# A change to a kernel

A Trainium2 kernel in raw Bass. Each change is traced through the code before it is run; then its result is given, and at the end why.

## The inputs

From the reference program:

~~~python
D_MODEL = 1024
BATCH = 1
SEQ = 1024
DEPTH = 1
HEAD_DIM = 64
ATTN_HEADS = 8
ATTN_KV_HEADS = 2
ATTN_GROUP = ATTN_HEADS // ATTN_KV_HEADS
WINDOW = 128
ATTN_WIDTH = ATTN_HEADS * HEAD_DIM
ATTN_KV_WIDTH = ATTN_KV_HEADS * HEAD_DIM
RET_HEADS = 4
RET_HEAD_DIM = 128
RET_WIDTH = RET_HEADS * RET_HEAD_DIM
RET_CHUNK = 128
PEER_HEADS = 8
PEER_N_KEYS = 128
PEER_N_EXPERTS = PEER_N_KEYS * PEER_N_KEYS
PEER_QUERY_DIM = 256
PEER_HALF_DIM = PEER_QUERY_DIM // 2
PEER_TOPK = 16
PEER_BLOCK = 128
DEEPNORM_ALPHA = (2 * DEPTH) ** 0.25
DEEPNORM_BETA = (8 * DEPTH) ** -0.25
LN_EPS = 1e-5
GN_EPS = 1e-5
IN_SPLITS = (ATTN_WIDTH, ATTN_KV_WIDTH, ATTN_KV_WIDTH, RET_WIDTH, RET_WIDTH, RET_WIDTH, RET_WIDTH, D_MODEL, D_MODEL)
IN_WIDTH = sum(IN_SPLITS)
V_COLUMN_GROUPS = (2, 5)
kernel_name = "hybrid_swa_retention_peer_deepnorm"
_drawn_inputs = setup_inputs
def setup_inputs(seed: int = 0) -> dict:
    key = jax.random.key(seed)
    ks = jax.random.split(key, 16)
    f32 = jnp.float32
    def normal(k, shape, scale):
        return jax.random.normal(k, shape, f32) * scale
    col_scale = np.concatenate([np.full((w,), DEEPNORM_BETA if i in V_COLUMN_GROUPS else 1.0, np.float32)
                                for i, w in enumerate(IN_SPLITS)])
    return {
        "x": normal(ks[0], (BATCH, SEQ, D_MODEL), 1.0),
        "w_in": normal(ks[1], (DEPTH, D_MODEL, IN_WIDTH), D_MODEL ** -0.5) * jnp.asarray(col_scale),
        "attn_sinks": normal(ks[2], (DEPTH, ATTN_HEADS), 0.5),
        "ret_gn_gain": 1.0 + normal(ks[3], (DEPTH, RET_WIDTH), 0.02),
        "w_attn_branch": normal(ks[4], (DEPTH, ATTN_WIDTH, D_MODEL), DEEPNORM_BETA * ATTN_WIDTH ** -0.5),
        "w_ret_branch": normal(ks[5], (DEPTH, RET_WIDTH, D_MODEL), DEEPNORM_BETA * RET_WIDTH ** -0.5),
        "w_out": normal(ks[6], (DEPTH, D_MODEL, D_MODEL), DEEPNORM_BETA * D_MODEL ** -0.5),
        "ln_mix_gain": 1.0 + normal(ks[7], (DEPTH, D_MODEL), 0.02),
        "ln_mix_bias": normal(ks[8], (DEPTH, D_MODEL), 0.02),
        "w_peer_query": normal(ks[9], (DEPTH, D_MODEL, PEER_HEADS * PEER_QUERY_DIM), D_MODEL ** -0.5),
        "peer_sub_keys": normal(ks[10], (DEPTH, 2, PEER_N_KEYS, PEER_HALF_DIM), PEER_HALF_DIM ** -0.5),
        "peer_down": normal(ks[11], (DEPTH, PEER_N_EXPERTS, D_MODEL), D_MODEL ** -0.5),
        "peer_up": normal(ks[12], (DEPTH, PEER_N_EXPERTS, D_MODEL), DEEPNORM_BETA),
        "ln_ffn_gain": 1.0 + normal(ks[13], (DEPTH, D_MODEL), 0.02),
        "ln_ffn_bias": normal(ks[14], (DEPTH, D_MODEL), 0.02),
    }
def setup_inputs(seed=0):
    import zlib
    import numpy as np
    out = dict(_drawn_inputs(seed))
    spreads = {}
    factors = {'attn_sinks': 4.683, 'ret_gn_gain': 5.16, 'ln_ffn_gain': 2.741, 'ln_ffn_bias': 2.873}
    for name, (base, spread) in spreads.items():
        noise = np.random.default_rng([zlib.crc32(name.encode()), seed]).standard_normal(out[name].shape)
        drawn = base * np.exp(spread * noise) if base else spread * noise
        out[name] = __import__('jax').numpy.asarray(drawn.astype(out[name].dtype))
    for name, factor in factors.items():
        out[name] = (out[name] * factor).astype(out[name].dtype)
    return out
~~~

## The kernel

This version passes the check below. Parts that the changes do not touch are left out, as marked.

~~~python
from contextlib import ExitStack
import concourse.bass as bass
import numpy as np
from concourse import mybir
F32 = mybir.dt.float32
U32 = mybir.dt.uint32
ALU = mybir.AluOpType
ACT = mybir.ActivationFunctionType
AX = mybir.AxisListType.X
P = 128
D = 1024
KD = D // P
S = 1024
TILES = 2
NT = TILES * P
BLOCKS = S // NT
HD, KVH, GROUP = 64, 2, 4
AH = KVH * GROUP
RH = 4
PH, TOPK, NK = 8, 16, 128
SLOTS = PH * TOPK
ALPHA = float(2.0 ** 0.25)
EPS = 1e-5
FAR = 1.0e30
LOWEST = -3.0e38
RING = 10
PAIR = 2
GROUPS = TILES * SLOTS // PAIR
TGROUPS = SLOTS // PAIR
DEPTH = 4
_ROUNDS = -(-GROUPS // (RING // PAIR))
_SHORT = _ROUNDS * (RING // PAIR) - GROUPS
PLACE = [j for r in range(_ROUNDS) for j in range(RING // PAIR - ((r + 1) * _SHORT // _ROUNDS > r * _SHORT // _ROUNDS))]
WRING = 2
KEPT = 3
BANKS = 4
QUARTER = SLOTS // 4
PARTS = (
    [("kv",), ("qa", 0), ("qa", 1), ("scores", 0, 0), ("probs", 0, 0), ("qr", 0),
     ("turn", 0, 0), ("scores", 0, 1), ("probs", 0, 1), ("qr", 1), ("pv", 0, 0), ("turn", 0, 1), ("scores", 1, 0),
     ("probs", 1, 0), ("kr", 0), ("pv", 0, 1), ("turn", 1, 0), ("scores", 1, 1), ("probs", 1, 1), ("kr", 1),
     ("pv", 1, 0), ("turn", 1, 1), ("vr", 0), ("pv", 1, 1), ("vr", 1),
     ("gr", 0), ("ret_scores", 0), ("gr", 1), ("ret_out", 0), ("ret_scores", 1), ("gate", 0),
     ("ret_turn", 0), ("ret_out", 1), ("gate", 1), ("ret_turn", 1)]
    + [p for m in range(0, KD, 2)
       for p in ([("gate", m), ("gate", m + 1)] if m else []) + [("branch", m), ("branch", m + 1)]]
    + [("out", n) for n in range(4)] + [("norm", 0), ("norm", 1), ("x1turn", 0), ("x1turn", 1)]
    + [p for h in range(PH) for p in [("query", h), ("halves", h)] + ([("pick", 0, h // 2)] if h % 2 else [])]
    + [("softmax", 0), ("gates", 0), ("publish",)]
)
TAIL = tuple([p for h in range(PH) for p in [("rank", h)] + ([("pick", 1, h // 2)] if h % 2 else [])] + [("softmax", 1), ("gates", 1)])
HEAD = 5
TAIL_AT = [HEAD + 2 * n for n in range(len(TAIL))]
TAIL_END = TAIL_AT[-1] + 1
AHEAD = 3
MIX_END = GROUPS - 7
_LONG = ("halves", "kv", "qa", "qr", "kr", "vr", "gr", "gate", "out", "query", "scores", "ret_out", "norm")
EFFORT = np.cumsum([4 if p[0] in _LONG else 2 for p in PARTS]).tolist()
PAIRS = [p for p in PARTS if p[0] in ("kv", "qa", "qr", "kr", "vr", "gr", "gate", "out", "query")
         or (p[0] == "branch" and p[1] % 2 == 0)]
PAIR_AT = {p: n for n, p in enumerate(PAIRS)}
for _m in range(1, KD, 2):
    PAIR_AT[("branch", _m)] = PAIR_AT[("branch", _m - 1)]
USES = []
for _p in PARTS:
    _n = {"scores": 2, "turn": 2, "ret_scores": 2, "ret_out": 2, "x1turn": 2, "norm": 0, "rank": 0, "pick": 0, "softmax": 0, "gates": 0, "probs": 0, "publish": 0}
    USES += [(*_p, i) for i in range(_n.get(_p[0], 1))]
USE_AT = {u: n for n, u in enumerate(USES)}
STREAM = PAIRS[KEPT:]
LAST_USE = [USE_AT[(p[0], p[1] + 1, 0) if p[0] == "branch" else (*p, 0)] for p in STREAM]
BANK_USES = [len(range(b, len(USES), BANKS)) for b in range(BANKS)]
BUF_PAIRS = [len(range(b, len(STREAM), WRING)) for b in range(WRING)]
C_IDENT, C_DIST, C_RMASK, C_QDEC, C_KDEC, C_IOTA, C_END = np.cumsum([0, P, 2 * P, RH * P, RH * P, RH, TOPK]).tolist()
R_MG, R_MB, R_FG, R_FB, R_GN, R_SINK, R_END = np.cumsum([0, D, D, D, D, RH * P, AH]).tolist()
def log_gammas():
    return np.log1p(-(2.0 ** (-5.0 - np.arange(RH, dtype=np.float32)))).astype(np.float32)
def constants():
    c = np.zeros((P, C_END), np.float32)
    c[:, C_IDENT:C_DIST] = np.eye(P)
    dist = (np.arange(P)[:, None] + P) - np.arange(2 * P)[None, :]
    c[:, C_DIST:C_RMASK] = np.where((dist >= 0) & (dist < P), dist, FAR)
    lg = log_gammas()
    pos = np.arange(P, dtype=np.float32)
    for h in range(RH):
        diff = pos[None, :] - pos[:, None]
        c[:, C_RMASK + h * P:C_RMASK + (h + 1) * P] = np.where(diff >= 0, np.exp(np.maximum(diff, 0) * lg[h]), 0)
        c[:, C_QDEC + h * P:C_QDEC + (h + 1) * P] = np.exp((pos + 1) * lg[h])[None, :]
        c[:, C_KDEC + h] = np.exp((P - 1 - pos) * lg[h])
    c[:, C_IOTA:C_END] = np.arange(TOPK)[None, :]
    return c
def build(nc, xT_d, xn_d, w_d, keys_d, const_d, par_d, rows_d, out_d):
    slopes = [float(2.0 ** (-8.0 * (h + 1) / AH)) for h in range(AH)]
    chunk_decay = [float(np.exp(np.float32(P) * g)) for g in log_gammas()]
    with ExitStack() as ctx:
        def sb(name, shape, dt=F32):
            return ctx.enter_context(nc.sbuf_tensor(name, shape, dt))
        def sem(name):
            return ctx.enter_context(nc.semaphore(name))
        ps = ctx.enter_context(nc.psum_tensor("ps", [P, 8, 512], F32))
        acc = ps[:, BANKS:8, :].rearrange("p (t a) b -> p t (a b)", t=TILES)
        const = sb("const", [P, C_END])
        ident = const[:, C_IDENT:C_DIST]
        dist = const[:, C_DIST:C_RMASK]
        rmask = const[:, C_RMASK:C_QDEC]
        qdec = const[:, C_QDEC:C_KDEC].rearrange("p (h i) -> p h i", h=RH)
        kdec = const[:, C_KDEC:C_IOTA]
        iota = const[:, C_IOTA:C_END]
        par = sb("par", [P, R_END])
        keys = sb("keys", [P, 2, NK])
        weights = sb("weights", [P, WRING, 2, KD, P])
        kept_weights = sb("kept_weights", [P, KEPT, 2, KD, P])
        rows = sb("rows", [P, RING, 2, D])
        xT = sb("xT", [P, KD, NT])
        x1n = sb("x1n", [P, TILES, D])
        qrT = x1n[:, 0, :].rearrange("p (h n) -> p h n", h=RH)
        krT = x1n[:, 1, :].rearrange("p (h n) -> p h n", h=RH)
        kT = sb("kT", [P, 3, P])
        v = sb("v", [P, 3, P])
        vr = sb("vr", [P, TILES, RH * P])
        pick8k = sb("pick8k", [P, 2, D])
        probs = pick8k[:, 0, :].rearrange("p (j s) -> p j s", j=GROUP)
        probsT = pick8k[:, 1, :].rearrange("p (k n) -> p k n", k=2)
        cand = pick8k[:, 0, 0:2 * TOPK * TOPK].rearrange("p (h c) -> p h c", h=2)
        attnT = sb("attnT", [P, GROUP, NT])
        gates = pick8k[:, 0, :].rearrange("p (i a n) -> p i a n", i=2, a=2)
        retT = pick8k[:, 1, :].rearrange("p (h n) -> p h n", h=RH)
        maskedT = sb("maskedT", [P, RH * P])
        ret = sb("ret", [P, RH * P])
        state = sb("state", [P, RH * P])
        merged = sb("merged", [P, KD, NT])
        qd = merged[:, 0:2, :].rearrange("p a b -> p (a b)").rearrange("p (h i) -> p h i", h=RH)
        kd = merged[:, 2:GROUP, :].rearrange("p a b -> p (a b)")
        qT = merged[:, 0:GROUP, :]
# ... lines 134 to 137 left out
        small = sb("small", [P, 32])
        stats = sb("stats", [P, RH, 6])
        mv = sb("mv", [P, RH, 2])
        rstd = sb("rstd", [P, RH])
        variance = sb("variance", [P, RH])
        roottmp = sb("roottmp", [P, RH])
        rest = vr[:, 0, :].rearrange("p (a c) -> p a c", a=2)
        val = maskedT[:, 0:2 * SLOTS].rearrange("p (a h k) -> p a h k", a=2, h=PH)
        idx = maskedT[:, 2 * SLOTS:].bitcast(U32).rearrange("p (a h k) -> p a h k", a=2, h=PH)
        topv = ret[:, 0:SLOTS].rearrange("p (h k) -> p h k", h=PH)
        topp = ret[:, SLOTS:2 * SLOTS].bitcast(U32)
        part_e, posu, posf, idxf = (ret[:, 2 * SLOTS + i * 2 * QUARTER:2 * SLOTS + (i + 1) * 2 * QUARTER].rearrange(
            "p (a s) -> p a s", a=2) for i in range(4))
        posu = posu.bitcast(U32)
        gsum = sb("gsum", [P, 2, PH])
        expert = sb("expert", [P, TILES, SLOTS], U32)
        gate = sb("gate", [P, TILES, SLOTS])
        x1 = sb("x1", [P, TILES, D])
        hdot = sb("hdot", [P, DEPTH, PAIR])
        hact = sb("hact", [P, DEPTH, PAIR])
        diag = sb("diag", [P, 2, PAIR, P])
        fstats = sb("fstats", [P, 2, 6])
        fmv = sb("fmv", [P, 2])
        frstd = sb("frstd", [P, 1])
        const_landed, par_landed, keys_landed = sem("const_landed"), sem("par_landed"), sem("keys_landed")
        landed = [sem(f"weights_landed{b}") for b in range(WRING)]
        kept_landed = [sem(f"kept_weights_landed{n}") for n in range(KEPT)]
        xT_landed, xn_landed = sem("xT_landed"), sem("xn_landed")
        bank_full = sem("bank_full")
        emptied = [sem(f"bank_emptied{b}") for b in range(BANKS)]
        state_zeroed = sem("state_zeroed")
        max_ready, exp_done, probs_ready = sem("max_ready"), sem("exp_done"), sem("probs_ready")
        scores_kept = sem("scores_kept")
        qd_ready, ret_ready, x1_ready = sem("qd_ready"), sem("ret_ready"), sem("x1_ready")
        gdiff_ready, gexp_done = sem("gdiff_ready"), sem("gate_exp_done")
        swish_tanh = sem("swish_tanh")
        mix_step, fin_step = sem("mix_step"), sem("fin_step")
        experts_published = sem("experts_published")
        published = sem("published")
        gathered = [sem(f"gathered{b}") for b in range(RING)]
        dots_done, gelu_done, gated, diag_ready = sem("dots_done"), sem("gelu_done"), sem("gated"), sem("diag_ready")
        up_done, acc_read = sem("up_done"), sem("acc_read")
        out_ready, stored = sem("out_ready"), sem("stored")
        passed = [sem("vector_passed"), sem("pool_passed")]
        pool_engine = nc.gpsimd
        def at(b, per, n):
            return b * per + n
        def started(b):
            return not isinstance(b, int) or b > 0
        def filled(b, *use):
            return at(b, len(USES), USE_AT[use] + 1)
        def bank_no(*use):
            return USE_AT[use] % BANKS
        def bank_of(*use):
            return ps[:, bank_no(*use), :]
        def free(b, *use):
            return at(b, BANK_USES[bank_no(*use)], USE_AT[use] // BANKS + 1)
        def stands(b, *uses, before=None):
            last = {bank_no(*u): u for u in sorted(uses, key=USE_AT.get)}
            return [(emptied[n], free(b, *u) + 1) for n, u in last.items() if before is None or n != bank_no(*before)]
        def buffer(g, i):
            return PLACE[g] * PAIR + i
        def arrived(b, g):
            return at(b, 16 * PLACE.count(PLACE[g]), 16 * PLACE[:g + 1].count(PLACE[g]))
        def used_before(b, g):
            n = max([m for m in range(g) if PLACE[m] == PLACE[g]], default=None)
            if n is None:
                return at(b, GROUPS, max(m for m in range(GROUPS) if PLACE[m] == PLACE[g]) + 1 - GROUPS) if started(b) else None
            return at(b, GROUPS, n + 1)
        def settle(eng):
            eng.sem_inc(passed[eng is pool_engine], 1)
        def spread(g, mix, done, ahead=False):
            share = EFFORT[-1] * (g - TAIL_END + 1) / (MIX_END - TAIL_END)
            goal = sum(effort <= share for effort in EFFORT)
            if ahead:
                goal = max(goal, min(AHEAD, g - TAIL_END + AHEAD + 1))
            while done[0] < goal:
                next(mix)
                done[0] += 1
        block = ctx.enter_context(nc.Block())
        @block.sync
        def _(sp):
            def loads(b):
                if started(b):
                    sp.wait_ge(bank_full, at(b, len(USES), 0))
                sp.dma_start(xT[:, :, :], xT_d[bass.ds(b, 1)].rearrange("b p k n -> (b p) k n")).then_inc(xT_landed, 16)
                if isinstance(b, int):
                    for n in range(KEPT):
                        sp.dma_start(kept_weights[:, n].rearrange("p u k c -> p (u k c)"), w_d[n]).then_inc(kept_landed[n], 16)
                        if n == 0:
                            sp.dma_start(const[:, :], const_d).then_inc(const_landed, 16)
                for n, pair in enumerate(STREAM):
                    if n >= WRING:
                        sp.wait_ge(bank_full, at(b, len(USES), LAST_USE[n - WRING] + 1))
                    elif started(b):
                        last = max(m for m in range(len(STREAM)) if m % WRING == n)
                        sp.wait_ge(bank_full, at(b - 1, len(USES), LAST_USE[last] + 1))
                    sp.dma_start(weights[:, n % WRING].rearrange("p u k c -> p (u k c)"),
                                 w_d[KEPT + n]).then_inc(landed[n % WRING], 16)
                    if isinstance(b, int) and n == WRING - 1:
                        sp.dma_start(par[:, :], par_d).then_inc(par_landed, 16)
                        sp.dma_start(keys[:, :, :], keys_d).then_inc(keys_landed, 16)
                    if pair == ("gate", 5):
                        sp.wait_ge(bank_full, filled(b, "ret_turn", 1, 0))
                        sp.dma_start(x1n[:, :, :],
                                     xn_d[bass.ds(b, 1)].rearrange("b p t d -> (b p) t d")).then_inc(xn_landed, 16)
            loads(0)
            with sp.Fori(1, BLOCKS) as b:
                loads(b)
        @block.gpsimd
        def _(pool):
            def gathers(b):
                for g in range(GROUPS):
                    t, s0 = g // TGROUPS, (g % TGROUPS) * PAIR
                    if g % TGROUPS == 0:
                        pool.wait_ge(experts_published, at(b, TILES, t + 1))
                    if used_before(b, g) is not None:
                        pool.wait_ge(up_done, used_before(b, g))
                        settle(pool)
                    for i in range(PAIR):
                        buf = buffer(g, i)
                        pool.indirect_dma_start(
                            out=rows[:, buf].rearrange("p a d -> p (a d)"), out_offset=None, in_=rows_d,
                            in_offset=bass.IndirectOffsetOnAxis(ap=expert[:, t, s0 + i:s0 + i + 1], axis=0),
                        ).then_inc(gathered[buf], 16)
            gathers(0)
            with pool.Fori(1, BLOCKS) as b:
                gathers(b)
        @block.scalar
        def _(act):
            def copy(out, use, b, scale=1.0, part=None):
                act.wait_ge(bank_full, filled(b, *use))
                bank = bank_of(*use)
                act.activation(out, bank if part is None else bank[part], ACT.Copy, scale=scale).then_inc(emptied[bank_no(*use)], 1)
            def mixer(b, parts=PARTS):
                for part in parts:
                    kind, *pos = part
                    if kind == "qa":
                        i = pos[0]
                        if i == 0 and started(b):
                            act.wait_ge(published, at(b, TILES, 0))
                        copy(qT[:, 2 * i:2 * i + 2, :].rearrange("p j n -> p (j n)"), (*part, 0), b, HD ** -0.5)
                    elif kind in ("qr", "kr"):
                        i = pos[0]
                        to = qrT if kind == "qr" else krT
                        copy(to[:, 2 * i:2 * i + 2, :].rearrange("p j n -> p (j n)"), (*part, 0), b,
                             P ** -0.5 if kind == "qr" else 1.0)
                    elif kind == "scores":
                        c, h = pos
                        n = c * KVH + h
                        lo = P if isinstance(b, int) and b == 0 and c == 0 else 0
                        act.wait_ge(max_ready, at(b, 2 * KVH, n + 1))
                        for j in range(GROUP):
# ... lines 291 to 297 left out
                    elif kind == "pv":
                        c, h = pos
                        half = slice(HD * h, HD * h + HD)
                        act.wait_ge(bank_full, filled(b, *part, 0))
                        bank = bank_of(*part, 0)
                        act.activation(attnT[half, :, c * P:c * P + P],
                                             bank[half].rearrange("p (j n) -> p j n", j=GROUP), ACT.Copy, scale=0.5).then_inc(emptied[bank_no(*part, 0)], 1)
                    elif kind in ("gr", "gate"):
                        n = pos[0]
                        act.wait_ge(bank_full, filled(b, *part, 0))
                        bank = bank_of(*part, 0)
                        if kind == "gate":
                            for bank_emptied, turn in stands(b, ("branch", n - 2, 0) if n >= 2 else ("gr", n, 0)):
                                act.wait_ge(bank_emptied, turn)
                        elif started(b):
                            for bank_emptied, turn in stands(b - 1, ("branch", KD - 2 + n, 0)):
                                act.wait_ge(bank_emptied, turn)
                        ins = act.activation(gates[:, n % 2].rearrange("p a n -> p (a n)"), bank, ACT.Tanh, scale=0.5)
                        if kind == "gate":
                            ins.then_inc(emptied[bank_no(*part, 0)], 1)
                        else:
                            ins.then_inc(swish_tanh, 1)
                    elif kind == "ret_turn":
                        c = pos[0]
                        act.wait_ge(bank_full, filled(b, *part, 0))
                        bank = bank_of(*part, 0)
                        act.activation(retT[:, :, c * P:c * P + P],
                                             bank.rearrange("p (h n) -> p h n", h=RH), ACT.Copy, scale=0.25).then_inc(emptied[bank_no(*part, 0)], 1)
                    elif kind == "x1turn":
                        t = pos[0]
                        for i in range(2):
                            act.wait_ge(bank_full, filled(b, *part, i))
                            bank = bank_of(*part, i)
                            act.activation(xT[:, 4 * i:4 * i + 4, t * P:t * P + P],
                                                 bank.rearrange("p (k n) -> p k n", k=4), ACT.Copy).then_inc(emptied[bank_no(*part, i)], 1)
                    elif kind == "halves":
                        h = pos[0]
                        act.wait_ge(bank_full, filled(b, *part, 0))
                        bank = bank_of(*part, 0)
                        act.activation(kept_scores[:, h].rearrange("p a n -> p (a n)"), bank[:, 2 * NK:], ACT.Copy).then_inc(scores_kept, 1)
                    elif kind == "query":
                        copy(queryT[:, :, :].rearrange("p a n -> p (a n)"), (*part, 0), b)
                    elif kind == "softmax":
                        t = pos[0]
                        act.wait_ge(gdiff_ready, at(b, TILES, t + 1))
                        act.activation(topv[:, :, :], topv[:, :, :], ACT.Exp).then_inc(gexp_done, 1)
                    yield
            def weigh(b, g):
                t, s0 = g // TGROUPS, (g % TGROUPS) * PAIR
                act.wait_ge(dots_done, at(b, GROUPS, g + 1))
                act.activation(hact[:, g % DEPTH, :], hdot[:, g % DEPTH, :], ACT.Gelu).then_inc(gelu_done, 1)
                act.wait_ge(gelu_done, at(b, GROUPS, g + 1))
                for i in range(PAIR):
                    ins = act.activation(hact[:, g % DEPTH, i:i + 1], hact[:, g % DEPTH, i:i + 1], ACT.Copy,
                                         scale=gate[:, t, s0 + i:s0 + i + 1])
                ins.then_inc(gated, 1)
                act.wait_ge(gated, at(b, GROUPS, g + 1))
                if g > 1 or started(b):
                    act.wait_ge(up_done, at(b, GROUPS, g - 1))
                for i in range(PAIR):
                    ins = act.activation(diag[:, g % 2, i, :], ident, ACT.Copy, scale=hact[:, g % DEPTH, i:i + 1])
                ins.then_inc(diag_ready, 1)
            def head(b):
                for g in range(HEAD):
                    weigh(b, g)
                if started(b):
                    store(b - 1, 1)
            def body(b, mix):
                done = [0]
                tail = mixer(b, TAIL)
                for g in range(HEAD, GROUPS):
                    weigh(b, g)
                    if g in TAIL_AT:
                        next(tail)
                    if mix:
                        spread(g - 1, mix, done)
                    if g == TGROUPS + 13:
                        store(b, 0)
            def store(b, t):
                act.wait_ge(out_ready, at(b, TILES, t + 1))
                act.dma_start(out_d[bass.ds(b, 1), t].rearrange("b p d -> (b p) d"), x1[:, t, :]).then_inc(stored, 16)
            act.wait_ge(const_landed, 16)
            for _ in mixer(0):
                pass
            head(0)
            with act.Fori(0, BLOCKS - 1) as b:
                body(b, mixer(b + 1))
                head(b + 1)
            body(BLOCKS - 1, None)
            store(BLOCKS - 1, 1)
            act.wait_ge(stored, 16 * TILES * BLOCKS)
        @block.tensor
        def _(pe):
            def mixer(b, parts=PARTS):
                for part in parts:
                    kind, *pos = part
                    if part in PAIR_AT:
                        n = PAIR_AT[part] - KEPT
                        if n < 0:
                            if isinstance(b, int):
                                pe.wait_ge(kept_landed[n + KEPT], 16)
                            w = kept_weights[:, n + KEPT]
                        else:
                            if kind != "branch" or pos[0] % 2 == 0:
                                pe.wait_ge(landed[n % WRING], at(b, 16 * BUF_PAIRS[n % WRING], 16 * (n // WRING + 1)))
                            w = weights[:, n % WRING]
                    if part == ("kv",):
                        pe.wait_ge(xT_landed, at(b, 16, 16))
                    if isinstance(b, int) and part == ("turn", 0, 0):
                        pe.wait_ge(const_landed, 16)
                    if isinstance(b, int) and part == ("halves", 0):
                        pe.wait_ge(keys_landed, 16)
                    last = None
                    if kind in ("qa", "qr", "kr", "gate", "query", "kv", "vr", "gr"):
                        if part == ("query", 0):
                            for bank_emptied, turn in stands(b, *(("x1turn", t, i) for t in range(TILES) for i in range(2)), before=(*part, 0)):
                                pe.wait_ge(bank_emptied, turn)
                        pe.wait_ge(emptied[bank_no(*part, 0)], free(b, *part, 0))
                        bank = bank_of(*part, 0)
                        for u in range(2):
                            if kind in ("vr", "gr") or (kind == "kv" and u == 1):
                                for t in range(TILES):
                                    at_col = TILES + t if kind == "kv" else t * 2 + u
                                    o = bank[:, at_col * P:(at_col + 1) * P]
                                    for k in range(KD):
                                        last = pe.matmul(o, xT[:, k, t * P:t * P + P], w[:, u, k, :],
                                                         start=k == 0, stop=k == KD - 1)
                            else:
                                for k in range(KD):
                                    last = pe.matmul(bank[:, u * NT:u * NT + NT], w[:, u, k, :], xT[:, k, :],
                                                     start=k == 0, stop=k == KD - 1)
                        last.then_inc(bank_full, 1)
                    elif kind == "scores":
                        c, h = pos
                        if part == ("scores", 0, 0):
                            for bank_emptied, turn in stands(b, ("kv", 0), ("qa", 0, 0), ("qa", 1, 0), before=(*part, 0)):
                                pe.wait_ge(bank_emptied, turn)
                        half = slice(HD * h, HD * h + HD)
                        for i in range(2):
                            pe.wait_ge(emptied[bank_no(*part, i)], free(b, *part, i))
                            bank = bank_of(*part, i)
                            for j in range(2):
                                last = pe.matmul(bank[:, j * NT:(j + 1) * NT], qT[half, 2 * i + j, c * P:c * P + P],
                                                 kT[half, c:c + 2, :].rearrange("p a n -> p (a n)"),
                                                 start=True, stop=True)
                            last.then_inc(bank_full, 1)
                    elif kind == "turn":
                        c, h = pos
                        pe.wait_ge(probs_ready, at(b, 2 * KVH, c * KVH + h + 1))
                        for k in range(2):
                            pe.wait_ge(emptied[bank_no(*part, k)], free(b, *part, k))
# ... lines 449 to 463 left out
                    elif kind == "ret_scores":
                        c = pos[0]
                        if c == 0:
                            for bank_emptied, turn in stands(b, *((m, i, 0) for m in ("qr", "kr") for i in range(2)), before=(*part, 0)):
                                pe.wait_ge(bank_emptied, turn)
                        tok = slice(c * P, c * P + P)
# ... lines 470 to 479 left out
                        last.then_inc(bank_full, 1)
                    elif kind == "ret_out":
                        c = pos[0]
                        if isinstance(b, int) and c == 0:
                            pe.wait_ge(state_zeroed, 1)
                        for bank_emptied, turn in stands(b, *((("vr", 0, 0), ("vr", 1, 0)) if c == 0 else (("ret_out", 0, 1),)), ("ret_scores", c, 0), ("ret_scores", c, 1), before=(*part, 0)):
                            pe.wait_ge(bank_emptied, turn)
                        pe.wait_ge(qd_ready, at(b, TILES, c + 1))
                        pe.wait_ge(emptied[bank_no(*part, 0)], free(b, *part, 0))
                        bank = bank_of(*part, 0)
                        for h in range(RH):
                            o = slice(h * P, h * P + P)
                            pe.matmul(bank[:, o], maskedT[:, o], vr[:, c, o], start=True, stop=False)
                            last = pe.matmul(bank[:, o], qd[:, h, :], state[:, o], start=False, stop=True)
                        last.then_inc(bank_full, 1)
                        pe.wait_ge(emptied[bank_no(*part, 1)], free(b, *part, 1))
                        bank = bank_of(*part, 1)
                        for h in range(RH):
                            o = slice(h * P, h * P + P)
                            last = pe.matmul(bank[:, o], kd[:, o], vr[:, c, o], start=True, stop=True)
                        last.then_inc(bank_full, 1)
                    elif kind == "ret_turn":
# ... lines 502 to 507 left out
                        last.then_inc(bank_full, 1)
                    elif kind == "branch":
                        m = pos[0]
                        if m == 0:
# ... lines 512 to 520 left out
                    elif kind == "out":
                        if pos[0] == 0:
                            for bank_emptied, turn in stands(b, *(("branch", m, 0) for m in range(KD)), before=(*part, 0)):
                                pe.wait_ge(bank_emptied, turn)
                        pe.wait_ge(emptied[bank_no(*part, 0)], free(b, *part, 0))
# ... lines 526 to 533 left out
                    elif kind == "x1turn":
                        t = pos[0]
                        pe.wait_ge(x1_ready, at(b, TILES, t + 1))
                        for i in range(2):
# ... lines 538 to 542 left out
                            last.then_inc(bank_full, 1)
                    elif kind == "halves":
                        h = pos[0]
                        for bank_emptied, turn in stands(b, ("query", h, 0), before=(*part, 0)):
                            pe.wait_ge(bank_emptied, turn)
                        pe.wait_ge(emptied[bank_no(*part, 0)], free(b, *part, 0))
# ... lines 549 to 556 left out
            def up(b, g):
                t, s0 = g // TGROUPS, (g % TGROUPS) * PAIR
                if g % TGROUPS == 0 and started(b):
                    pe.wait_ge(acc_read, at(b, TILES, t - 1))
                pe.wait_ge(diag_ready, at(b, GROUPS, g + 1))
                for i in range(PAIR):
                    buf = buffer(g, i)
                    for n in range(2):
                        last = pe.matmul(acc[:, t, n * 512:n * 512 + 512], diag[:, g % 2, i, :],
                                         rows[:, buf, 1, n * 512:n * 512 + 512],
                                         start=s0 + i == 0, stop=s0 + i == SLOTS - 1, skip_group_check=True)
                last.then_inc(up_done, 1)
            def head(b):
                if started(b):
                    up(b - 1, GROUPS - 1)
                for g in range(HEAD - 1):
                    up(b, g)
            def body(b, mix):
                done = [0]
                for g in range(HEAD, GROUPS):
                    if mix:
                        spread(g, mix, done, ahead=True)
                    up(b, g - 1)
            for _ in mixer(0):
# ... lines 581 to 588 left out
        def _(dve):
            def mixer(b, parts=PARTS):
                chain = 0 if parts is PARTS else MIX_STEPS
                def count():
                    nonlocal chain
                    chain += 1
                    return at(b, MIX_STEPS + TAIL_STEPS, chain)
                def top16(vals, ids, src, scratch):
                    dve.max(vals[:, 0:8], src).then_inc(mix_step, 1)
                    dve.wait_ge(mix_step, count())
                    settle(dve)
                    dve.max_index(ids[:, 0:8], vals[:, 0:8], src)
                    dve.match_replace(scratch, vals[:, 0:8], src, LOWEST).then_inc(mix_step, 1)
                    dve.wait_ge(mix_step, count())
                    settle(dve)
                    dve.max(vals[:, 8:16], scratch).then_inc(mix_step, 1)
                    dve.wait_ge(mix_step, count())
                    settle(dve)
                    return dve.max_index(ids[:, 8:16], vals[:, 8:16], scratch)
                def combine(h):
                    sums = cand[:, h % 2, :]
                    dve.tensor_tensor(sums.rearrange("p (i j) -> p i j", i=TOPK),
                                      val[:, 0, h].unsqueeze(2).to_broadcast([P, TOPK, TOPK]),
                                      val[:, 1, h].unsqueeze(1).to_broadcast([P, TOPK, TOPK]), ALU.add).then_inc(mix_step, 1)
                    dve.wait_ge(mix_step, count())
                    settle(dve)
                    top16(topv[:, h, :], topp[:, h * TOPK:(h + 1) * TOPK], sums, rest[:, 0, :]).then_inc(mix_step, 1)
                    dve.wait_ge(mix_step, count())
                    settle(dve)
                for part in parts:
                    kind, *pos = part
                    first = isinstance(b, int) and b == 0
                    if kind == "kv":
                        dve.wait_ge(bank_full, filled(b, *part, 0))
                        bank = bank_of(*part, 0)
# ... lines 624 to 627 left out
                        dve.tensor_copy(v[:, 1:3, :].rearrange("p a n -> p (a n)"), bank[:, NT:]).then_inc(emptied[bank_no(*part, 0)], 1)
                    elif kind == "scores":
                        c, h = pos
                        lo = P if first and c == 0 else 0
                        if first and (c, h) == (0, 0):
                            dve.wait_ge(const_landed, 16)
# ... lines 634 to 642 left out
                        for bank_emptied, turn in stands(b, (*part, 0), (*part, 1)):
                            dve.wait_ge(bank_emptied, turn)
                        dve.tensor_reduce(small[:, 0:4], probs[:, :, lo:], AX, ALU.max).then_inc(mix_step, 1)
                        dve.wait_ge(mix_step, count())
                        sinks = par[:, R_SINK + h * GROUP:R_SINK + (h + 1) * GROUP]
                        dve.tensor_tensor(small[:, 0:4], small[:, 0:4], sinks, ALU.max).then_inc(mix_step, 1)
                        dve.wait_ge(mix_step, count())
                        dve.tensor_scalar(small[:, 4:8], small[:, 0:4], -1.0, None, ALU.mult)
                        dve.tensor_tensor(small[:, 8:12], sinks, small[:, 0:4], ALU.subtract).then_inc(max_ready, 1)
                    elif kind == "probs":
                        c, h = pos
                        lo = P if first and c == 0 else 0
                        dve.wait_ge(exp_done, at(b, 2 * KVH, c * KVH + h + 1))
                        dve.tensor_tensor(small[:, 20:24], small[:, 12:16], small[:, 16:20], ALU.add).then_inc(mix_step, 1)
# ... lines 657 to 662 left out
                        ins.then_inc(probs_ready, 1)
                    elif kind == "vr":
                        i = pos[0]
                        dve.wait_ge(bank_full, filled(b, *part, 0))
                        bank = bank_of(*part, 0)
                        dve.tensor_copy(vr[:, :, i * NT:i * NT + NT],
                                              bank.rearrange("p (t n) -> p t n", t=TILES)).then_inc(emptied[bank_no(*part, 0)], 1)
                    elif kind == "gr":
                        i = pos[0]
                        dve.wait_ge(bank_full, filled(b, *part, 0))
# ... lines 673 to 682 left out
                    elif kind == "ret_scores":
# ... lines 684 to 689 left out
                        dve.tensor_tensor(kd[:, :].rearrange("p (h n) -> p h n", h=RH),
                                                bank.rearrange("p (h n) -> p h n", h=RH),
                                                kdec.unsqueeze(2).to_broadcast([P, RH, P]), ALU.mult).then_inc(emptied[bank_no(*part, 1)], 1)
                        for bank_emptied, turn in stands(b, ("qr", 0, 0), ("qr", 1, 0)):
                            dve.wait_ge(bank_emptied, turn)
                        dve.tensor_tensor(qd[:, :, :], qrT[:, :, c * P:c * P + P], qdec, ALU.mult).then_inc(qd_ready, 1)
                    elif kind == "ret_out":
                        c = pos[0]
                        dve.wait_ge(bank_full, filled(b, *part, 0))
# ... lines 699 to 714 left out
                        ins.then_inc(emptied[bank_no(*part, 0)], 1)
                        for bank_emptied, turn in stands(b, (*part, 0), ("gr", 0, 0), ("gr", 1, 0)):
                            dve.wait_ge(bank_emptied, turn)
                        dve.tensor_tensor(ret[:, :], ret[:, :], swish[:, c, :], ALU.mult).then_inc(ret_ready, 1)
# ... lines 719 to 724 left out
                        ins.then_inc(emptied[bank_no(*part, 1)], 1)
                    elif kind == "branch":
                        m = pos[0]
                        dve.wait_ge(bank_full, filled(b, *part, 0))
                        bank = bank_of(*part, 0)
                        g = gates[:, m % 2].rearrange("p a n -> p (a n)")
                        for bank_emptied, turn in stands(b, ("gate", m, 0)):
                            dve.wait_ge(bank_emptied, turn)
                        dve.scalar_tensor_tensor(out=g, in0=g, scalar=1.0, in1=bank,
# ... lines 734 to 737 left out
                    elif kind == "out":
# ... lines 739 to 744 left out
                        dve.scalar_tensor_tensor(out=to, in0=to, scalar=ALPHA,
                                                       in1=bank.rearrange("p (t n) -> p t n", t=TILES),
                                                       op0=ALU.mult, op1=ALU.add).then_inc(emptied[bank_no(*part, 0)], 1)
                    elif kind == "norm":
                        t = pos[0]
                        if t == 0:
# ... lines 751 to 770 left out
                        dve.tensor_tensor(x1n[:, t, :], x1n[:, t, :], par[:, R_MB:R_FG], ALU.add).then_inc(x1_ready, 1)
                    elif kind == "halves":
                        h = pos[0]
                        dve.wait_ge(scores_kept, at(b, PH, h + 1))
# ... lines 775 to 781 left out
                    elif kind == "rank":
# ... lines 783 to 786 left out
                        combine(h)
                    elif kind == "pick":
                        t, q = pos
                        slots = slice(q * QUARTER, (q + 1) * QUARTER)
# ... lines 791 to 816 left out
                    elif kind == "gates":
# ... lines 818 to 823 left out
                        if started(b):
                            dve.wait_ge(diag_ready, at(b - 1, GROUPS, TGROUPS * (t + 1)))
                        dve.tensor_tensor(gate[:, t, :].rearrange("p (h k) -> p h k", h=PH), topv[:, :, :],
                                               gsum[:, 1, :].unsqueeze(2).to_broadcast([P, PH, TOPK]), ALU.mult).then_inc(mix_step, 1)
                        dve.wait_ge(mix_step, count())
                    elif kind == "publish":
                        publish(b, 0)
                    if part == parts[-1]:
                        assert chain == (MIX_STEPS if parts is PARTS else MIX_STEPS + TAIL_STEPS), chain
                    yield
            def inverse_root(step, count, out, var, tmp):
# ... lines 835 to 847 left out
            def publish(b, t):
                if started(b):
                    dve.wait_ge(stored, at(b - 1, 16 * TILES, 16 * (t + 1)))
                dve.tensor_copy(x1[:, t, :], x1n[:, t, :]).then_inc(published, 1)
            def finish(b, t):
                n, out = 0, x1[:, t, :]
                def count():
                    nonlocal n
                    n += 1
                    return at(b, FIN_STEPS * TILES, FIN_STEPS * t + n)
# ... lines 858 to 878 left out
            MIX_STEPS, TAIL_STEPS, FIN_STEPS = 188, 112, 16
            def dots(b, g):
                t = g // TGROUPS
                if g % TGROUPS == 0:
                    dve.wait_ge(published, at(b, TILES, t + 1))
                if g >= DEPTH or started(b):
                    dve.wait_ge(gelu_done, at(b, GROUPS, g - DEPTH + 1))
                for i in range(PAIR):
                    buf = buffer(g, i)
                    dve.wait_ge(gathered[buf], arrived(b, g))
                    ins = dve.tensor_tensor_reduce(rows[:, buf, 0, :], rows[:, buf, 0, :], x1[:, t, :], 1.0, 0.0,
                                                   ALU.mult, ALU.add, hdot[:, g % DEPTH, i:i + 1])
                ins.then_inc(dots_done, 1)
            def head(b):
                output = finish(b - 1, 1) if started(b) else None
                for g in range(HEAD):
                    dots(b, g)
                    if output and 2 <= g <= 4:
                        next(output)
            def body(b, mix):
                done = [0]
                tail = mixer(b, TAIL)
                output = finish(b, 0)
                for g in range(HEAD, GROUPS):
                    dots(b, g)
                    if g in TAIL_AT:
                        next(tail)
                    if g == TAIL_END:
                        publish(b, 1)
                    if mix:
                        spread(g - 1, mix, done)
                    if g in (TGROUPS + 6, TGROUPS + 8, TGROUPS + 10):
                        next(output)
# ... lines 912 to 928 left out
def kernel(**inputs):
# ... lines 930 to 934 left out
    x = a["x"][0]
    splits = _np.cumsum([0, AH * HD, KVH * HD, KVH * HD, RH * P, RH * P, RH * P, RH * P, D, D])
    qa, ka, va, qr, kr, vr, gr, ga, gb = (a["w_in"][0][:, splits[i]:splits[i + 1]] for i in range(9))
    def unit(w):
        return w.reshape(-1, P, P).transpose(1, 0, 2)
    heads = _np.concatenate([_np.r_[j * HD:(j + 1) * HD, (j + GROUP) * HD:(j + GROUP + 1) * HD] for j in range(GROUP)])
    qa = qa[:, heads]
    wa, wr = a["w_attn_branch"][0][heads], a["w_ret_branch"][0]
    wo, wq = a["w_out"][0], a["w_peer_query"][0]
    def col(w, n):
        return unit(w[:, n * P:(n + 1) * P])
    def pair(p):
        kind, i = p[0], p[1] if len(p) > 1 else 0
        if kind == "kv":
            return col(ka, 0), col(va, 0)
        if kind == "gate":
            return col(ga, i), col(gb, i)
        if kind == "branch":
            return tuple(_np.concatenate([col(wa, m), col(wr, m)], axis=1) for m in (i, i + 1))
        w = {"qa": qa, "qr": qr, "kr": kr, "vr": vr, "gr": gr, "out": wo, "query": wq}[kind]
        return col(w, 2 * i), col(w, 2 * i + 1)
    weights = _np.stack([_np.stack(pair(p), axis=1).reshape(P, 2 * D) for p in PAIRS])
# ... lines 957 to 969 left out
    args = [nc.dram_tensor(k, v.shape, _mybir.dt.from_np(v.dtype), kind="ExternalInput").ap()
            for k, v in arrays.items()]
    out = nc.dram_tensor("out_dram", (BLOCKS, TILES, P, D), F32, kind="ExternalOutput").ap()
# ... lines 973 to 976 left out
~~~

## The check

Each version is built for the chip and then run in the instruction-level simulator with its race detector on. The run must end, and the outputs must be finite and agree with the reference within bounds. A version can fail by a data race, a semaphore race, a deadlock, NaN or inf, wrong values, a read of memory that it has not written, or a refusal by the build. The simulator fills memory that was never written with NaN and refuses most reads of bytes that still belong to an earlier tile. The race detector takes semaphore waits and drains, with what follows from them, as order. Queue order serves between TensorE's matmuls and transposes, except in the row-tile case below; on another engine it does not order a compute instruction's write after an earlier compute instruction's read, whatever the distance. It also counts as data races, when nothing orders them, two engines on one PSUM bank and 32-partition quadrant, reads included; two matmuls from different row tiles of one tiling mode into one bank and quadrant; and two Pool instructions in which different Q7 cores both read or both write the same 16 partitions, the cores being counted from each operand's start partition. A wait on an engine's compute instruction covers its earlier compute instructions. Most reads of SBUF or PSUM bytes last written under another tensor's name are refused, padding included.

## Change 1, to the kernel above

~~~diff
--- before.py
+++ after.py
@@ -54,8 +54,9 @@
 TAIL_END = TAIL_AT[-1] + 1
 AHEAD = 3
 MIX_END = GROUPS - 7
-_LONG = ("halves", "kv", "qa", "qr", "kr", "vr", "gr", "gate", "out", "query", "scores", "ret_out", "norm")
-EFFORT = np.cumsum([4 if p[0] in _LONG else 2 for p in PARTS]).tolist()
+_EFFORT = dict.fromkeys(("kv", "qa", "qr", "kr", "vr", "gr", "gate", "out", "query"), 5) | dict.fromkeys(
+    ("branch", "ret_out", "norm"), 3) | dict.fromkeys(("scores", "halves", "pick"), 2)
+EFFORT = np.cumsum([_EFFORT.get(p[0], 1) for p in PARTS]).tolist()
 PAIRS = [p for p in PARTS if p[0] in ("kv", "qa", "qr", "kr", "vr", "gr", "gate", "out", "query")
          or (p[0] == "branch" and p[1] % 2 == 0)]
 PAIR_AT = {p: n for n, p in enumerate(PAIRS)}
@@ -210,7 +211,7 @@
             share = EFFORT[-1] * (g - TAIL_END + 1) / (MIX_END - TAIL_END)
             goal = sum(effort <= share for effort in EFFORT)
             if ahead:
-                goal = max(goal, min(AHEAD, g - TAIL_END + AHEAD + 1))
+                goal = max(goal, min(AHEAD, (g - TAIL_END) // 2 + AHEAD + 1))
             while done[0] < goal:
                 next(mix)
                 done[0] += 1
@@ -370,7 +371,7 @@
                     if g in TAIL_AT:
                         next(tail)
                     if mix:
-                        spread(g - 1, mix, done)
+                        spread(g, mix, done)
                     if g == TGROUPS + 13:
                         store(b, 0)
             def store(b, t):
~~~

### Trace

1. Hunks in order.
 - `EFFORT` gets new weights: 5 for kv, qa, qr, kr, vr, gr, gate, out, query; 3 for branch, ret_out, norm; 2 for scores, halves, pick; otherwise 1.
 - The `ahead` floor in `spread` becomes `(g - TAIL_END) // 2 + AHEAD + 1`, used only by TensorE.
 - ScalarE's `body` calls `spread(g, ...)` instead of `spread(g - 1, ...)`. No buffer, bank, semaphore, tag, shape or index changes; only the place of mixer parts among the groups moves.

2. Constants: GROUPS = 128, TGROUPS = 64. TAIL has 8 + 4 + 2 = 14 parts, so TAIL_AT is 5, 7, ..., 31, TAIL_END = 32 and MIX_END = 121. Efforts: pairs before the gates 55; scores 8, probs 4, turn 4, pv 4; ret_scores 2, ret_out 6, ret_turn 2; gate 40, branch 24, out 20; norm 6, x1turn 2; query 40, halves 16, pick 8, last three 3. The total is 244.

3. Does every part run exactly once? The share is 244*(g-31)/89. At g=31 it is 0 and no effort is <= 0. At g=120 it is 244*89/89 = 244 exactly, so the goal is all PARTS. TensorE and ScalarE finish at trip 120, VectorE (`g - 1`) at 121, all below 128. Later goals stay at `len(PARTS)`, so `next(mix)` never overruns.

4. The floor: at g=25 it is -4+4 = 0; at 26, 1; at 28, 2; at 30 and after, 3. Kv, qa 0 and qa 1 of block b+1 therefore start on TensorE at 26, 28 and 30 instead of 29, 30 and 31. May they run beside the tail? They read xT and `kept_weights` and write banks 0 to 2. xT arrives after `sp.wait_ge(bank_full, at(b, len(USES), 0))`, which needs only block b's mixer fills. Each bank waits on `emptied[...]`, and TAIL has no bank uses. `acc` lies in banks 4 to 7. The early start closes on those waits.

5. Does ScalarE's earlier mix meet VectorE's tail data? Its first trip with a positive share is 32, after its own tail ended at 31. Kv has no printed ScalarE branch; qa 0 (effort 10) comes at g-31 >= 3.65, g=35. It waits on `published` at 2(b+1), met by `publish(b, 1)` at VectorE's g=32. That follows rank, pick and gates, and a wait covers that engine's earlier instructions. The aliases in merged, x1n, pick8k, ret and maskedT are therefore released before any ScalarE mixer write of block b+1.

6. ScalarE parts formerly followed `weigh(g)` one group later, so some `dots_done` cover is lost. Did a mixer order rest on it? Block 0 runs all of `mixer(0)` before any `weigh`, so orders inside one block come from the mixer's own semaphores. Cross-block ones are the qa wait above and the `stands(b - 1, ("branch", ...))` wait before gr. The lost cover is not needed by any printed line.

7. Can the new order deadlock? ScalarE at trip k does `weigh(k)` and then parts up to goal(k), while VectorE reaches those parts at k+1, after `dots(k+1)`.
 - `dots(k+1)` waits for `gelu_done` of group k-3, already done.
 - Its gather needs a ring place: 26 rounds, two of them short, give a reuse distance of at least 4. So it needs up(k-3) at most, issued on TensorE's trip k-2.
 - That trip's mix needs VectorE trip k-1 and ScalarE trip k-2 at most. Its diag comes from `weigh(k-3)`.
 - `weigh(k+1)` waits for up(k-1), on TensorE's trip k, behind parts up to goal(k). Those need ScalarE's trip k and VectorE's k+1, both ahead of `weigh(k+1)`.
 The chain only goes backwards.

8. Middle trip: TensorE's `scores` 0,0 has effort 17, so g=38. It waits for kv emptied (VectorE trip 34) and qa 0, qa 1 (ScalarE 35 and 37). These are earlier trips.

9. Later overwrites: the first pick, at effort 193, comes at goal(102), VectorE trip 103. `expert[:, 0]` was last read by gathers up to group 63, whose arrival dots(63) waited for. `gate[:, 0]` is guarded by `diag_ready` at 64. `x1[:, 0]` is guarded by `stored`, with `store(b, 0)` at g=77 and its `out_ready` from output steps at 70 to 74.

10. Chain counts: MIX_STEPS and TAIL_STEPS follow part order, not trip; VectorE's tail ends at 31 and PARTS starts at 33. SBUF and instruction forms are unchanged. Parts of `mixer`, `finish` and TensorE's scope are left out; no verdict rests on them.

11. Forecast: it passes. The riskiest access is ScalarE's earlier qT write in merged, closed by `act.wait_ge(published, at(b, TILES, 0))`. A residual risk is a cross-block order in the left-out lines.

Verdict before the run: it passes the check (chance of passing: 90 in 100).

### Result

The version passed the check.

## Why change 1 passed

A near version deadlocked:

~~~text
DeadlockException: Deadlock detected!
simulate(): machine quiescent with 7 timeline(s) still parked — deadlock:
  Core 0: ACT waits for PE, PE waits for ACT.
  The program has branches, so an instruction said to be still to come may never run.
  Core 0: ACT is stuck at I-4132 (Activation, kernel.py:359): up_done (Sem144) is 103 and must be >= 104. PE I-6652 (Matmult, kernel.py:566) adds 1 on each pass of its loop, and PE is stuck in that loop at I-8349; 251 more instructions would add to it.
[cut]
~~~

From that version to this one:

~~~diff
--- before.py
+++ after.py
@@ -372,5 +372,5 @@
                         next(tail)
                     if mix:
-                        spread(g - 1, mix, done)
+                        spread(g, mix, done)
                     if g == TGROUPS + 13:
                         store(b, 0)
~~~

The place most likely to break is the order of mixer parts against `weigh` on ScalarE. The rule comes from the code: TensorE's trip k runs mix up to goal(k) before `up(b, g - 1)`, and ScalarE's `weigh` of group k+1 waits for that `up`. With `spread(g, mix, done)`, ScalarE reaches goal(k) in trip k, before `weigh` of k+1, so TensorE can always be served.

The near version ran `spread(g - 1, mix, done)`, reaching goal(k) only after `weigh` of k+1. That is harmful once one goal step adds both a part and a TensorE part that needs ScalarE's copy of it. The new `_EFFORT` gives halves 2, while a step is 244/89 = 2.74. Share(103) is 197.39 and share(104) is 200.13; query 2 ends at 198 and halves 2 at 200, so both enter at 104.

The message fits: `up_done` at 103, needing 104, is `weigh` of group 105 in block 0. It needs `up` of group 103, behind TensorE's trip 104. There TensorE is likely at halves 2, in `stands(b, ("query", h, 0), before=(*part, 0))`, waiting for a copy ScalarE would make only after that `weigh`.

Before the change, `g - 1` was safe here: query and halves both weighed 4, against a step of 254/89 = 2.85, so one step could not admit both.

On a chip. No chip run of this version is shown, and a pass in the simulator leaves that open.

The trace in hindsight. Step 7 decided it: `weigh(k+1)` waits for up(k-1), behind parts that ScalarE's trip k and VectorE's trip k+1 supply, and none of those needs that `up`. It stated the general order but did not name the query 2 and halves 2 pair at trip 104 that makes the new call necessary. VectorE may stay one trip behind, because `dots` waits on `gelu_done` four groups back and on ring places reused at least four groups apart, not on up(k-1). Step 10 is wrong that VectorE's PARTS start at trip 33: there the share is share(32) = 2.74, below kv's effort of 5, so kv comes at trip 34, as step 8 has it; the verdict does not turn on this. The pass settles, for the simulator, the cross-block orders that step 11 left open; steps 6, 9 and 10 leaned in part on left-out mixer and `finish` lines.

To carry over. When changed effort weights or offsets move interleaved parts between engines' trips, check whether one goal step can admit a part and its consumer, and whether the producing engine reaches that goal before its next wait on the consuming engine.
